# A change to a kernel

A Trainium2 kernel in Tile. Each change is traced through the code before it is run; then its result is given, and at the end why.

## The inputs

From the reference program:

~~~python
D_MODEL = 1024
BATCH = 1
SEQ = 512
DEPTH = 2
GRID_W = 64
CTX_LEN = 256
N_MIXERS = 2
N_HEADS = 16
N_KV_HEADS = 4
HEAD_DIM = 64
GROUP = N_HEADS // N_KV_HEADS
Q_WIDTH = N_HEADS * HEAD_DIM
KV_WIDTH = N_KV_HEADS * HEAD_DIM
WINDOW = 128
BLOCK = 128
SPAN = BLOCK + 2 * WINDOW
ROPE_BASE = 10000.0
AXIS_DIM = HEAD_DIM // 2
FOURIER_GROUPS = 4
FOURIER_GROUP_CH = D_MODEL // FOURIER_GROUPS
D_FF = 2816
N_MOD = 9
LN_EPS = 1e-5
ALPHA = (2.0 * DEPTH) ** 0.25
BETA = (8.0 * DEPTH) ** -0.25
NEG_INF = -1e30
N_ATTN_LAYERS = (DEPTH + N_MIXERS - 1) // N_MIXERS
N_FOURIER_LAYERS = (DEPTH + N_MIXERS - 2) // N_MIXERS
kernel_name = "hybrid_window_sink_gqa_fnet_macaron_deepnorm"
_drawn_inputs = setup_inputs
def setup_inputs(seed: int = 0) -> dict:
    key = jax.random.key(seed)
    ks = jax.random.split(key, 16)
    def nrm(k, shape, s):
        return jax.random.normal(k, shape, jnp.float32) * s
    qkv_w = Q_WIDTH + 2 * KV_WIDTH
    return {
        "x": nrm(ks[0], (BATCH, SEQ, D_MODEL), 1.0),
        "c": nrm(ks[1], (BATCH, D_MODEL), 1.0),
        "ctx": nrm(ks[2], (BATCH, CTX_LEN, D_MODEL), 1.0),
        "c_ctx": nrm(ks[3], (D_MODEL,), 1.0),
        "mod_w": nrm(ks[4], (DEPTH, D_MODEL, N_MOD * D_MODEL), D_MODEL ** -0.5),
        "mod_b": nrm(ks[5], (DEPTH, N_MOD * D_MODEL), 0.02),
        "ln_g": 1.0 + nrm(ks[6], (DEPTH, 3, D_MODEL), 0.02),
        "ln_b": nrm(ks[7], (DEPTH, 3, D_MODEL), 0.02),
        "ffn_wi": nrm(ks[8], (DEPTH, 2, D_MODEL, 2 * D_FF), D_MODEL ** -0.5),
        "ffn_wo": nrm(ks[9], (DEPTH, 2, D_FF, D_MODEL), BETA * D_FF ** -0.5),
        "attn_wqkv": nrm(ks[10], (N_ATTN_LAYERS, D_MODEL, qkv_w), D_MODEL ** -0.5),
        "attn_bqkv": nrm(ks[11], (N_ATTN_LAYERS, qkv_w), 0.02),
        "attn_wo": nrm(ks[12], (N_ATTN_LAYERS, Q_WIDTH, D_MODEL), BETA * Q_WIDTH ** -0.5),
        "attn_sink": nrm(ks[13], (N_ATTN_LAYERS, N_HEADS), 1.0),
        "fourier_wo": nrm(ks[14], (N_FOURIER_LAYERS, D_MODEL, D_MODEL), BETA * D_MODEL ** -0.5),
    }
def setup_inputs(seed=0):
    import zlib
    import numpy as np
    out = dict(_drawn_inputs(seed))
    spreads = {}
    factors = {'mod_b': 4.112, 'attn_bqkv': 8.0, 'attn_sink': 8.0}
    for name, (base, spread) in spreads.items():
        noise = np.random.default_rng([zlib.crc32(name.encode()), seed]).standard_normal(out[name].shape)
        drawn = base * np.exp(spread * noise) if base else spread * noise
        out[name] = __import__('jax').numpy.asarray(drawn.astype(out[name].dtype))
    for name, factor in factors.items():
        out[name] = (out[name] * factor).astype(out[name].dtype)
    return out
~~~

## The kernel

This version passes the check below. Parts that the changes do not touch are left out, as marked.

~~~python
import math
from contextlib import ExitStack
import numpy as np
import concourse.bass as bass
import concourse.tile as tile
from concourse import mybir
from concourse._compat import with_exitstack
F32 = mybir.dt.float32
F32R = mybir.dt.float32r
AF = mybir.ActivationFunctionType
ALU = mybir.AluOpType
P = 128
D = 1024
KC = D // P
SEQ = 512
NT = SEQ // P
CTX = 256
NCT = CTX // P
DFF = 2816
NF = DFF // P
NPAIR = NF
DEPTH = 2
HEADS = 16
KVH = 4
GRP = HEADS // KVH
HD = 64
FG = 4
FCH = D // FG
GRID_W = 64
ALPHA = float((2.0 * DEPTH) ** 0.25)
EPS = 1e-5
NEG = -1e30
RAW_AHEAD = 5
SPLIT_AHEAD = 3
TAIL = 4
HEAD = 6
HEAD_TURN = 2
HEAD_PE = 2
SLOTS = 37
PBUFS = 2
EVAC_DVE = (2,)
CORE_FETCH = 7
CORE_TILES = 5
class Pinned:
    def __init__(self, tc, engine):
        self.tc, self.engine, self.on = tc, engine, False
    def __getattr__(self, name):
        f = getattr(self.engine, name)
        def call(*args, **kw):
            ins = f(*args, **kw)
            if self.on:
                self.tc.keep_in_program_order(ins)
            return ins
        return call
class Engines:
    def __init__(self, tc):
        nc = tc.nc
        self.tensor, self.vector, self.scalar = (Pinned(tc, e) for e in (nc.tensor, nc.vector, nc.scalar))
        self.gpsimd, self.sync = nc.gpsimd, nc.sync
        self.tensor.on = True
    def pin(self, on):
        self.vector.on = self.scalar.on = on
class Emitter:
    def __init__(self, ctx, tc, ins, out):
        self.tc = tc
        self.nc = Engines(tc)
        self.ins = ins
        self.out = out
        self.pool = ctx.enter_context(tc.tile_pool(name="sb", bufs=1))
        self.psum = ctx.enter_context(
            tc.tile_pool(name="ps", bufs=4, space=bass.MemoryType.PSUM)
        )
        self.n = 0
    def name(self, s):
        self.n += 1
        return f"{s}_{self.n}"
    def const(self, shape, dtype, nm):
        return self.pool.tile(shape, dtype, tag=nm, name=nm, bufs=1)
    def slot(self, shape, dtype=F32, nm="s"):
        return self.pool.tile(shape, dtype, tag="slot", name=self.name(nm), bufs=SLOTS)
    def small(self, shape, nm="sm"):
        return self.pool.tile(shape, F32, tag="small", name=self.name(nm), bufs=24)
    def hbuf(self, shape, nm):
        return self.pool.tile(shape, F32R, tag="h", name=self.name(nm), bufs=2)
    def bank2(self, nm="ps"):
        return self.psum.tile([P, 1024], F32, tag="ps", name=self.name(nm), bufs=4)
    def mm(self, out, lhsT, rhs, start, stop):
        self.nc.tensor.matmul(out, lhsT, rhs, start=start, stop=stop)
    def turn(self, out, src):
        self.nc.tensor.transpose(out, src, self.ident)
    def split(self, hi, lo, src):
        self.nc.scalar.copy(hi, src)
        self.nc.vector.tensor_tensor(lo, src, hi.bitcast(F32), ALU.subtract)
    def mm3(self, out, s_hi, s_lo, m_hi, m_lo, start, stop):
        mm = self.mm
        mm(out, s_hi, m_hi, start=start, stop=False)
        mm(out, s_lo, m_hi, start=False, stop=False)
        mm(out, s_hi, m_lo, start=False, stop=stop)
    def plan(self, items):
        self.items = items
        self.raws = {}
        self.parts = {}
        self.n_raw = 0
        self.n_split = 0
        self.row_of = {}
    def load_raw(self, top):
        while self.n_raw < min(top, len(self.items)):
            r = self.slot([P, 1024], F32, "wr")
            self.nc.sync.dma_start(r, self.items[self.n_raw])
            self.raws[self.n_raw] = r
            self.n_raw += 1
    def gate_next(self):
        j = self.n_split
        self.load_raw(j + 1)
        row = self.row_of.pop(j, None)
        if row is not None:
            self.nc.vector.tensor_tensor(self.raws[j], self.raws[j], row, ALU.mult)
    def weights(self, i, ahead=SPLIT_AHEAD):
        top = len(self.items)
        while self.n_split < min(i + ahead + 1, top):
            self.load_raw(max(self.n_split + 1, i + max(RAW_AHEAD, ahead + 2) + 1))
            self.gate_next()
            j = self.n_split
            hi = self.slot([P, 1024], F32R, "wh")
            lo = self.slot([P, 1024], F32R, "wl")
            self.split(hi, lo, self.raws.pop(j))
            self.parts[j] = (hi, lo)
            self.n_split += 1
        return self.parts[i]
    def mod_plan(self, jobs):
        self.jobs = [(l, v, streams, k) for (l, v, streams) in jobs for k in range(KC)]
        self.mraw = {}
        self.n_mraw = 0
        self.n_job = 0
        self.acc = {}
        self.due = []
    def mod_reduce(self, l, v, s, a):
        nc = self.nc
        ps = self.bank2(nm="mp")
        for c in range(KC):
            self.turn(ps[:, c * P : (c + 1) * P], a[:, c * P : (c + 1) * P])
        col = self.col(l, s, v)
        t = self.small([P, KC], "mc")
        nc.vector.tensor_reduce(
            out=t, in_=ps.rearrange("p (c k) -> p c k", c=KC), axis=mybir.AxisListType.X, op=ALU.add
        )
        nc.vector.tensor_tensor(col, t, self.mod_b[l][:, v * KC : (v + 1) * KC], ALU.add)
    def mod_steps(self, n, ahead=2):
        nc = self.nc
        for _ in range(n):
            if self.n_job >= len(self.jobs):
                break
            while self.n_mraw < min(self.n_job + ahead + 1, len(self.jobs)):
                l, v, _, k = self.jobs[self.n_mraw]
                r = self.slot([P, 1024], F32, "mr")
# ... lines 156 to 163 left out
            for s in streams:
                sc = self.silu_c[:, s, k : k + 1]
                if k == 0:
                    a = self.slot([P, 1024], F32, "acc")
                    self.acc[s] = a
                    nc.vector.tensor_scalar(a, r, sc, None, ALU.mult)
                else:
                    a = self.acc[s]
                    nc.vector.scalar_tensor_tensor(a, r, sc, a, ALU.mult, ALU.add)
                if k == KC - 1:
                    self.due.append((self.n_job + 3, (l, v, s, self.acc.pop(s))))
    def mod_finish(self, upto):
        if upto > self.n_job:
            self.mod_steps(upto - self.n_job)
        while self.due:
            self.mod_reduce(*self.due.pop(0)[1])
    def col(self, l, s, v):
        return self.mod[l][s][:, v * KC : (v + 1) * KC]
    def affine_plain(self, l, s, j):
        G = self.small([P, KC], "G")
        self.nc.vector.tensor_scalar(G, self.col(l, s, 3 * j + 1), 1.0, None, ALU.add)
        return G, self.col(l, s, 3 * j)
    def affine_ln(self, l_ln, j_ln, l, s, j):
        nc = self.nc
        at = (l_ln * 3 + j_ln) * KC
        g = self.ln_g[:, at : at + KC]
        b = self.ln_b[:, at : at + KC]
        s1 = self.small([P, KC], "s1")
        G = self.small([P, KC], "G")
        B = self.small([P, KC], "B")
        nc.vector.tensor_scalar(s1, self.col(l, s, 3 * j + 1), 1.0, None, ALU.add)
        nc.vector.tensor_tensor(G, g, s1, ALU.mult)
        nc.vector.tensor_tensor(B, b, s1, ALU.mult)
        nc.vector.tensor_tensor(B, B, self.col(l, s, 3 * j), ALU.add)
        return G, B
    def gate_row(self, l, s, j, scale):
        nc = self.nc
        g = self.col(l, s, 3 * j + 2)
        ps = self.bank2(nm="gp")
        row = self.slot([P, 1024], F32, "gr")
        for c in range(KC):
            self.turn(
                ps[:, c * P : (c + 1) * P], g[:, c : c + 1].broadcast_to([P, P]))
        nc.scalar.activation(row, ps, AF.Copy, scale=scale)
        return row
    def fold(self, row, w0, n):
        for f in range(n):
            self.row_of[w0 + f] = row
    def ln_rows(self, l, j):
        rows = []
        for nm in ("ln_g_row", "ln_b_row"):
            r = self.slot([P, 1024], F32, nm)
            self.nc.sync.dma_start(r, self.ins[nm][l * 3 + j : l * 3 + j + 1].broadcast_to([P, D]))
            rows.append(r)
        return rows
    def norm_stage(self, st, t):
# ... lines 220 to 223 left out
        for h in range(2):
            sl = slice(h * 512, (h + 1) * 512)
            if "gate" in st:
                nc.vector.tensor_tensor(z[:, sl], y[:, sl], st["gate"][:, sl], ALU.mult)
                nc.vector.scalar_tensor_tensor(z[:, sl], x[:, sl], ALPHA, z[:, sl], ALU.mult, ALU.add)
            else:
                nc.vector.scalar_tensor_tensor(z[:, sl], x[:, sl], ALPHA, y[:, sl], ALU.mult, ALU.add)
            nc.vector.bn_stats(stats[:, h, :], z[:, sl])
        mv = self.small([P, 2], "mv")
        nc.vector.bn_aggr(mv, stats.rearrange("p a b -> p (a b)"))
        ve = self.small([P, 1], "ve")
        nc.vector.tensor_scalar(ve, mv[:, 1:2], EPS, None, ALU.add)
        rs = self.small([P, 1], "rs")
        nc.gpsimd.tensor_tensor(rs, ve, self.mhalf[:, 0:1], ALU.pow)
        if st["affine"] is None:
            st["n"][t] = (z, mv, rs)
            return
        nm = self.small([P, 1], "nm")
        nc.vector.scalar_tensor_tensor(nm, mv[:, 0:1], -1.0, rs, ALU.mult, ALU.mult)
        nc.scalar.activation(z, z, AF.Identity, bias=nm, scale=rs)
        st["n"][t] = z
    def flip_stage(self, st, t):
        nc = self.nc
        n = st["n"][t]
        G, B = st["affine"]
        ps = self.bank2(nm="tp")
        for c in range(KC):
            self.turn(ps[:, c * P : (c + 1) * P], n[:, c * P : (c + 1) * P])
        ht = self.slot([P, KC, P], F32, "ht")
        for c in range(KC):
            src = ps[:, c * P : (c + 1) * P]
            if c < KC // 2:
                nc.scalar.activation(ht[:, c], src, AF.Identity, bias=B[:, c : c + 1], scale=G[:, c : c + 1])
            else:
                nc.vector.tensor_scalar(ht[:, c], src, G[:, c : c + 1], B[:, c : c + 1], ALU.mult, ALU.add)
        for (hi, lo, k0, k1) in st["h"]:
            sl = slice(t * P, (t + 1) * P)
            self.split(hi[:, :, sl], lo[:, :, sl], ht[:, k0:k1])
    def keep_stage(self, st, t):
        nc = self.nc
        g, b = st["rows"]
        n, x = st["n"].pop(t), st["x"][t]
        nc.pin(True)
        nc.vector.tensor_tensor(x, n, g, ALU.mult)
        nc.vector.tensor_tensor(x, x, b, ALU.add)
        nc.pin(False)
    def out_stage(self, st, t):
        nc = self.nc
        g, b = st["rows"]
        (z, mv, rs), x = st["n"].pop(t), st["x"][t]
        for h in range(2):
            sl = slice(h * 512, (h + 1) * 512)
            nc.vector.scalar_tensor_tensor(z[:, sl], z[:, sl], mv[:, 0:1], g[:, sl], ALU.subtract, ALU.mult)
            nc.vector.scalar_tensor_tensor(x[:, sl], z[:, sl], rs, b[:, sl], ALU.mult, ALU.add)
            nc.sync.dma_start(self.out[t * P : (t + 1) * P, sl], x[:, sl])
    def ffn_up(self, pairs, h, N, quota, us, first=None, halves=False, late=None, held=None):
        nc = self.nc
        per = 1024 // N
        held = held or {}
        def ops(k):
            for hi, lo, k0, k1 in h:
                if k0 <= k < k1:
                    return hi[:, k - k0], lo[:, k - k0]
        def products(p, ps, sl):
            for half in range(2):
                if pairs[p][half] is None:
                    continue
                w_hi, w_lo = self.weights(pairs[p][half])
                o = ps[:, half * 512 + sl.start : half * 512 + sl.stop]
                for k in range(KC):
                    ws = slice(k * P, (k + 1) * P)
                    hh, hl = ops(k)
                    self.mm3(o, w_hi[:, ws], w_lo[:, ws], hh[:, sl], hl[:, sl], k == 0, k == KC - 1)
        def gated(p, ps):
            if p % per == 0:
                us.append(self.slot([P, per, N], F32, "u"))
            u = us[-1][:, p % per]
            sg = self.slot([P, N], F32, "sg")
            nc.scalar.activation(sg, ps[:, :N], AF.Silu)
            nc.vector.tensor_tensor(u, ps[:, 512 : 512 + N], sg, ALU.mult)
        p_late = NPAIR - 2
        p_first = 2
        start = self.n_job
        for p in range(NPAIR):
            if p == 0 and halves:
                for q in range(p_first):
                    held[q] = self.bank2(nm="up")
                    products(q, held[q], slice(0, N // 2))
                    if q == 0:
                        first[0]()
                for q in range(p_first):
                    products(q, held[q], slice(N // 2, N))
            elif p == 1 and first is not None and not halves:
                first[0]()
            if p == p_first + 1 and first is not None:
                first[1]()
            if p == p_late:
                late()
            if p in held:
                ps = held.pop(p)
                if not halves or p >= p_first:
                    products(p, ps, slice(0, N))
            else:
                ps = self.bank2(nm="up")
                products(p, ps, slice(0, N))
            gated(p, ps)
            if quota and p < p_late:
                goal = start + -(-quota * (p + 1) // p_late)
                self.mod_steps(goal - self.n_job)
    def project(self, w0, nf, stat, st, ntok, mid=None, keep=True):
        mm = self.mm
        st["y"] = {}
        st["n"] = {}
        ss = {}
        def one(f, t, halfs=(0, 1)):
            w_hi, w_lo = self.parts[w0 + f]
            s_hi, s_lo = ss[f]
            if t not in st["y"]:
                st["y"][t] = self.bank2(nm="y")
            y = st["y"][t]
            sl = slice(t * P, (t + 1) * P)
            for i, (s, w) in enumerate(((s_hi, w_hi), (s_hi, w_lo), (s_lo, w_hi))):
                for half in halfs:
                    cs = slice(half * 512, (half + 1) * 512)
                    mm(y[:, cs], s[:, sl], w[:, cs], start=(f == 0 and i == 0), stop=(f == nf - 1 and i == 2))
        body = nf - TAIL
        for f in range(body):
            self.weights(w0 + f, ahead=max(SPLIT_AHEAD, min(TAIL + 4, SPLIT_AHEAD + f - (body - 6))))
            ss[f] = stat(f)
            if f == body // 2 and mid is not None:
                mid()
            for t in range(ntok):
                one(f, t)
            self.parts.pop(w0 + f)
        for f in range(body, nf):
            self.weights(w0 + f, ahead=nf + 3 - f)
            ss[f] = stat(f)
        flips = []
        for t in range(ntok):
            for half in range(2):
                for f in range(body, nf):
                    one(f, t, (half,))
            self.norm_stage(st, t)
            if st["affine"] is None:
                self.out_stage(st, t)
                continue
            flips.append(t)
            if t > 0:
                self.flip_stage(st, flips.pop(0))
        for f in range(body, nf):
            self.parts.pop(w0 + f)
        def flip():
            self.flip_stage(st, flips.pop(0))
        def keeps():
            if keep:
                for t in range(ntok):
                    self.keep_stage(st, t)
        return flip, keeps
    def halves_of(self, us, N, count=NF):
        per = 1024 // N
        cache = {}
        def stat(f):
            i = f // per
            if i not in cache:
                n = min(per, count - i * per)
                hi = self.slot([P, per, N], F32R, "uh")
                lo = self.slot([P, per, N], F32R, "ul")
                self.split(hi[:, :n], lo[:, :n], us[i][:, :n])
                cache[i] = (hi, lo)
            hi, lo = cache[i]
            return hi[:, f % per], lo[:, f % per]
        return stat
    def new_h(self, nm):
        hi = self.hbuf([P, KC, SEQ], nm + "h")
        lo = self.hbuf([P, KC, SEQ], nm + "l")
        return [(hi, lo, 0, KC)]
    def half_step(self, ups, down, h, x, N, l, s, j, nxt, quota, first=None, halves=False, held=None, mid=None, out_h=None, keep=True, fold=True):
        us = []
        stat = self.halves_of(us, N)
        st = {}
        def late():
            self.mod_finish(self.n_job)
            gate = self.gate_row(l, s, j, 0.5)
            if fold:
                self.fold(gate, down, NF)
            else:
                st["gate"] = gate
            stat(0)
        self.ffn_up(ups, h, N, quota, us, first=first, halves=halves, late=late, held=held)
        st["x"] = x() if callable(x) else x
        def middle():
            if mid is not None:
                mid()
            if keep:
                st["rows"] = self.ln_rows(l, j)
        st["affine"] = None if nxt is None else self.affine_ln(l, j, nxt[0], s, nxt[1])
        if nxt is not None:
            st["h"] = out_h() if out_h is not None else self.new_h("h")
        rest = self.project(down, NF, stat, st, N // P, mid=middle, keep=keep)
        return rest, st
    def head(self):
        nc = self.nc
        ins = self.ins
        sync = nc.sync
        h = self.new_h("h0")
        hi, lo = h[0][0], h[0][1]
        banks = [self.bank2(nm="up") for _ in range(3)]
        scratch = self.bank2(nm="ms")
        G = self.const([P, KC], F32, "G0")
        raws, xts, ws = {}, {}, {}
        def load(k):
            raws[k] = []
            for i in range(2):
                r = self.slot([P, 4, 256], F32, "m0")
                sync.dma_start(r, ins["mod_head"][k, i])
                raws[k].append(r)
            if k % 2 == 0:
                xts[k // 2] = self.slot([P, 2, SEQ], F32, "xt")
                sync.dma_start(xts[k // 2], ins["xT"][k // 2])
            ws[k] = self.slot([P, HEAD * P], F32, "wr")
            sync.dma_start(ws[k], ins["wi_head"][k])
        accs = {}
        n_dve = KC - HEAD_PE
        def gather(k, part):
# ... lines 448 to 451 left out
            for i in range(cut if part else 0, n_dve if part else cut):
                r = raws[k][i // 4][:, i % 4]
                sc = self.silu_c[:, 0, i : i + 1]
                a = acc[:, i % 2]
                if i < 2:
                    nc.vector.tensor_scalar(a, r, sc, None, ALU.mult)
                else:
                    nc.vector.scalar_tensor_tensor(a, r, sc, a, ALU.mult, ALU.add)
            if part == 1:
                nc.vector.tensor_tensor(acc[:, 0], acc[:, 0], acc[:, 1], ALU.add)
        def reduce(k):
            at = (k % 2) * 512
            acc = accs.pop(k)
            for j in range(2):
                o = scratch[:, at + j * 256 + P : at + j * 256 + P + 1]
                for i in range(n_dve, KC):
                    self.mm(o, raws[k][i // 4][:, i % 4, j * P : (j + 1) * P], self.silu_c[:, 0, i : i + 1], i == n_dve, i == KC - 1)
            for j in range(2):
                self.turn(scratch[:, at + j * 256 : at + j * 256 + P], acc[:, 0, j * P : (j + 1) * P])
        def columns(k):
            at = (k % 2) * 512
            t = self.small([P, 2], "mc")
            nc.vector.tensor_reduce(
                out=t, in_=scratch[:, at : at + 512].rearrange("p (c k) -> p c k", c=2)[:, :, : P + (HEAD_PE > 0)],
                axis=mybir.AxisListType.X, op=ALU.add,
            )
            cols = slice(k, k + KC + 1, KC)
            nc.vector.tensor_tensor(mod[:, cols], t, self.mod_b[0][:, cols], ALU.add)
            nc.vector.tensor_scalar(G[:, k : k + 1], mod[:, KC + k : KC + k + 1], 1.0, None, ALU.add)
        parts = {}
        def w_split(k):
            wh = self.slot([P, HEAD * P], F32R, "wh")
            wl = self.slot([P, HEAD * P], F32R, "wl")
            nc.scalar.copy(wh, ws[k])
            (nc.vector.tensor_tensor(wl, ws[k], wh.bitcast(F32), ALU.subtract))
            parts[k] = (wh, wl)
        def h_split(k):
            src = xts[k // 2][:, k % 2]
            nc.scalar.activation(src, src, AF.Identity, bias=mod[:, k : k + 1], scale=G[:, k : k + 1])
            nc.scalar.copy(hi[:, k], src)
            (nc.vector.tensor_tensor(lo[:, k], src, hi[:, k].bitcast(F32), ALU.subtract))
        def products(k, m0, m1):
            wh, wl = parts[k]
            for m in range(m0, m1):
                cs = slice(m * P, (m + 1) * P)
                o = banks[m // 2][:, (m % 2) * 512 : (m % 2 + 1) * 512]
                self.mm3(o, wh[:, cs], wl[:, cs], hi[:, k], lo[:, k], k == 0, k == KC - 1)
# ... lines 499 to 529 left out
    def constants(self):
        nc, ins, sync = self.nc, self.ins, self.nc.sync
        self.ident = self.const([P, P], F32, "ident")
        sync.dma_start(self.ident, ins["ident"])
        self.mhalf = self.const([P, 1], F32, "mhalf")
        nc.vector.memset(self.mhalf, -0.5)
        self.mod_b, self.mod = [], []
        for l in range(DEPTH):
            b = self.const([P, 9 * KC], F32, f"mod_b{l}")
            sync.dma_start(b, ins["mod_b"][l])
            self.mod_b.append(b)
            self.mod.append([self.const([P, 9 * KC], F32, f"mod{l}_{s}") for s in range(2 if l == 0 else 1)])
    def run(self):
# ... lines 543 to 551 left out
        def add(*aps):
            at = len(items)
            items.extend(aps)
            return at
        def ffn_items(i, head=0):
            ups = []
            for p in range(NPAIR):
                pair = []
                for s in range(2):
                    pair.append(None if 2 * p + s < head else add(wi[i, p, s]))
                ups.append(tuple(pair))
            return ups, add(*[wo[i, f] for f in range(NF)])
# ... lines 564 to 569 left out
        w_l2 = ffn_items(2)
        w_t1 = add(ins["dft1"])
        w_t2 = add(*[ins["dft2"][i] for i in range(4)])
        w_fo = add(*[ins["fourier_wo"][k] for k in range(KC)])
# ... lines 574 to 580 left out
        h, held = self.head()
# ... lines 582 to 586 left out
        def load_x():
            for t in range(NT):
                r = self.slot([P, D], F32, "x")
                sync.dma_start(r, ins["x"][t])
                x.append(r)
            return x
        ch = []
        def ctx_input():
            cxt = []
            for i in range(2):
                r = self.slot([P, 4, CTX], F32, "cxt")
                sync.dma_start(r, ins["ctxT"][i])
                cxt.append(r)
            G, B = self.affine_plain(0, 1, 0)
            for i in range(2):
                hi = self.slot([P, 4, CTX], F32R, "chh")
                lo = self.slot([P, 4, CTX], F32R, "chl")
                for k in range(4):
                    kk = 4 * i + k
                    src = cxt[i][:, k]
                    nc.vector.tensor_scalar(src, src, G[:, kk : kk + 1], B[:, kk : kk + 1], ALU.mult, ALU.add)
                self.split(hi, lo, cxt[i])
                ch.append((hi, lo, 4 * i, 4 * i + 4))
        rest, st = self.half_step(
            w_l0[0], w_l0[1], h, load_x, SEQ, 0, 0, 0, (0, 1), 5 * KC, held=held, mid=ctx_input
        )
        h1 = st["h"]
        def load_cx():
            cx = []
            for t in range(NCT):
                r = self.slot([P, D], F32, "cx")
                sync.dma_start(r, ins["ctx"][t])
                cx.append(r)
            return cx
        def ctx_h():
            return [
                (self.slot([P, 4, CTX], F32R, "c2h"), self.slot([P, 4, CTX], F32R, "c2l"), 4 * i, 4 * i + 4)
                for i in range(2)
            ]
        rest, st = self.half_step(
            w_c0[0], w_c0[1], ch, load_cx, CTX, 0, 1, 0, (0, 1), 3 * KC, first=rest, out_h=ctx_h, keep=False, fold=False
        )
        self.fold(self.gate_row(0, 0, 1, 1.0), w_ao, KC)
        oT = self.attention(w_kv, w_q, w_ao, h1, st["h"], rest)
        st = dict(x=x)
        st["affine"] = self.affine_ln(0, 1, 0, 0, 2)
        st["h"] = self.new_h("h")
        def rows_01():
            st["rows"] = self.ln_rows(0, 1)
        rest = self.project(w_ao, KC, self.halves_of(oT, SEQ, KC), st, NT, mid=rows_01)
        rest, st = self.half_step(
            w_l1[0], w_l1[1], st["h"], x, SEQ, 0, 0, 2, (1, 0), 5 * KC, first=rest, halves=True
        )
        rest, st = self.half_step(
            w_l2[0], w_l2[1], st["h"], x, SEQ, 1, 0, 0, (1, 1), 5 * KC, first=rest, halves=True
        )
        self.fold(self.gate_row(1, 0, 1, 1.0), w_fo, KC)
        fT = self.fourier(w_t1, w_t2, w_fo, st["h"], rest)
        st = dict(x=x)
        st["affine"] = self.affine_ln(1, 1, 1, 0, 2)
        st["h"] = self.new_h("h")
        keeps = rest[1]
        def rows_11():
            keeps()
            st["rows"] = self.ln_rows(1, 1)
        rest = self.project(w_fo, KC, self.halves_of(fT, SEQ, KC), st, NT, mid=rows_11)
        rest, st = self.half_step(
            w_l3[0], w_l3[1], st["h"], x, SEQ, 1, 0, 2, None, 0, first=rest, halves=True
        )
    def rope(self, src, tab_c, tab_s, nh):
        nc = self.nc
        ab = self.slot([P, 2, nh * HD], F32, "ra")
        a, b = ab[:, 0], ab[:, 1]
        s3 = src.rearrange("p (h d) -> p h d", d=HD)
        nc.vector.tensor_tensor(
            a.rearrange("p (h d) -> p h d", d=HD), s3,
            tab_c.unsqueeze(1).broadcast_to([P, nh, HD]), ALU.mult,
        )
        s5 = src.rearrange("p (h a t d) -> p h a t d", h=nh, a=2, t=2)
        b5 = b.rearrange("p (h a t d) -> p h a t d", h=nh, a=2, t=2)
        t4 = tab_s.rearrange("p (a t d) -> p a t d", a=2, t=2)
        for i in range(2):
            nc.vector.tensor_tensor(
                b5[:, :, :, i], s5[:, :, :, 1 - i],
                t4[:, :, i].unsqueeze(1).broadcast_to([P, nh, 2, HD // 4]), ALU.mult,
            )
        nc.vector.tensor_tensor(a, a, b, ALU.add)
        return a
    def attention(self, w_kv, w_q, w_ao, h1, ch, rest):
# ... lines 676 to 678 left out
        mm = self.mm
        tabs = self.slot([P, 4, NT, HD], F32, "rope")
        sync.dma_start(tabs, ins["rope"])
        bkv = self.slot([P, 512], F32, "bkv")
        sync.dma_start(bkv, ins["b_qkv"][:, D:].broadcast_to([P, 512]))
        def h_ops(t, k):
            for hi, lo, k0, k1 in (h1 if t < NT else ch):
                if k0 <= k < k1:
                    c = (t if t < NT else t - NT) * P
                    return hi[:, k - k0, c : c + P], lo[:, k - k0, c : c + P]
        KX = [self.slot([P, 2, SEQ], F32R, f"K{g}") for g in range(KVH)]
        KC_ = [self.slot([P, 2, 2, CTX], F32R, f"KC{g}") for g in range(KVH // 2)]
        V = []
        def kv_post(tp, ps):
            V.append(self.slot([P, 2, KVH, 2 * HD], F32, "V"))
            kv = self.slot([P, 2, 512], F32, "kvb")
            for tt in range(2):
                nc.vector.tensor_tensor(kv[:, tt], ps[:, tt * 512 : (tt + 1) * 512], bkv, ALU.add)
            kks = []
            for tt in range(2):
                t = 2 * tp + tt
                kr = kv[:, tt, :256]
                if t < NT:
                    kr = self.rope(kr, tabs[:, 0, t], tabs[:, 1, t], KVH)
                kk2 = self.slot([P, 2, KVH, 2, HD], F32, "kk2")
                k4 = kr.rearrange("p (h d) -> p h d", d=HD)
                for r in range(2):
                    nc.scalar.copy(kk2[:, 0, :, r].bitcast(F32R), k4)
                for r in range(2):
                    nc.vector.tensor_tensor(kk2[:, 1, :, r], k4, kk2[:, 0, :, r], ALU.subtract)
                kks.append(kk2)
            for tt in range(2):
                v4 = kv[:, tt, 256:512].rearrange("p (h d) -> p h d", d=HD).unsqueeze(2)
                nc.scalar.copy(
                    V[tp][:, tt].rearrange("p h (r d) -> p h r d", r=2), v4.broadcast_to([P, KVH, 2, HD])
                )
            return tp, kks
        def kv_flip(tp, kks, tt):
            t = 2 * tp + tt
            flip = self.bank2(nm="kt")
            for g in range(KVH):
                for part in range(2):
                    self.turn(
                        flip[:, (g * 2 + part) * P : (g * 2 + part + 1) * P],
                        kks[tt][:, part, g].rearrange("p r d -> p (r d)"),
                    )
            for g in range(KVH):
                src = flip[:, g * 256 : (g + 1) * 256].rearrange("p (r q) -> p r q", r=2)
                if t < NT:
                    dst = KX[g][:, :, t * P : (t + 1) * P]
                else:
                    dst = KC_[g // 2][:, g % 2, :, (t - NT) * P : (t - NT + 1) * P]
                nc.scalar.copy(dst, src)
        Q = {}
        def q_bias(tp, i, ps):
            qb = self.slot([P, 2, 512], F32, "qb")
            for tt in range(2):
                nc.vector.tensor_tensor(
                    qb[:, tt], ps[:, tt * 512 : (tt + 1) * 512], bq[:, i * 512 : (i + 1) * 512], ALU.add
                )
            return tp, i, qb, {}
        def q_rope(tp, i, qb, q2s, tt):
            t = 2 * tp + tt
            qr = self.rope(qb[:, tt], tabs[:, 2, t], tabs[:, 3, t], 8)
            q2 = self.slot([P, 8, 2, HD], F32, "q2")
            src = qr.rearrange("p (h d) -> p h d", d=HD)
            nc.scalar.copy(q2[:, :, 0].bitcast(F32R), src)
            nc.vector.tensor_tensor(q2[:, :, 1], src, q2[:, :, 0], ALU.subtract)
            q2s[tt] = q2
        def q_post(tp, i, ps):
            q = q_bias(tp, i, ps)
            for tt in range(2):
                q_rope(*q, tt)
            return q
        def q_flip(tp, i, qb, q2s, tt):
            flip = self.bank2(nm="qt")
            for j in range(8):
                self.turn(flip[:, j * P : (j + 1) * P], q2s[tt][:, j].rearrange("p r d -> p (r d)"))
            q = self.slot([P, 8, P], F32R, "Q")
            nc.scalar.copy(q, flip.rearrange("p (j q) -> p j q", q=P))
            Q[2 * tp + tt, i] = q
        bq = None
        def group(tp, w0, last=False, between=None):
            ps = self.bank2(nm="qkv")
            for tt in range(2):
                for kp in range(KC // 2):
                    w_hi, w_lo = self.weights(w0 + kp, ahead=3 - kp + (kp if last and tt else 0))
                    for kk in range(2):
                        k = 2 * kp + kk
                        ws = slice(kk * 512, (kk + 1) * 512)
                        s_hi, s_lo = h_ops(2 * tp + tt, k)
                        self.mm3(
                            ps[:, tt * 512 : (tt + 1) * 512], s_hi, s_lo, w_hi[:, ws], w_lo[:, ws],
                            k == 0, k == KC - 1,
                        )
                if tt == 0 and between is not None:
                    between()
            if last:
                self.weights(w0 + 3, ahead=4)
            return ps
        flip, keeps = rest
        nc.pin(True)
        ps = group(0, w_kv)
        flip()
        k0 = kv_post(0, ps)
        ps = group(1, w_kv, between=lambda: kv_flip(*k0, 0))
        kv_flip(*k0, 1)
        k1 = kv_post(1, ps)
        ps = group(2, w_kv, last=True, between=lambda: kv_flip(*k1, 0))
        kv_flip(*k1, 1)
        bq = self.slot([P, D], F32, "bq")
        sync.dma_start(bq, ins["b_qkv"][:, :D].broadcast_to([P, D]))
        k2 = kv_post(2, ps)
        ps = group(0, w_q[0], between=lambda: kv_flip(*k2, 0))
        kv_flip(*k2, 1)
        q00 = q_post(0, 0, ps)
        ps = group(1, w_q[0], last=True, between=lambda: q_flip(*q00, 0))
        q_flip(*q00, 1)
        q10 = q_post(1, 0, ps)
        mask = self.slot([P, 896], F32, "mask")
        sync.dma_start(mask, ins["mask"])
        sink = self.const([P, HEADS], F32, "sink")
        sync.dma_start(sink, ins["sink"].broadcast_to([P, HEADS]))
        oT = []
        def scores(g, b):
            lo_t, hi_t = max(b - 1, 0), min(b + 1, NT - 1)
            nw = (hi_t - lo_t + 1) * P
            win = [KX[g][:, part, lo_t * P : lo_t * P + nw] for part in range(2)]
            cx = [KC_[g // 2][:, g % 2, part] for part in range(2)]
            w_t = list(range(lo_t, hi_t + 1))
            c_t = list(range(NT, NT + NCT))
            segs = [(cx, CTX), (win, nw)] if b == NT - 1 else [(win, nw), (cx, CTX)]
            keys = c_t + w_t if b == NT - 1 else w_t + c_t
            total = nw + CTX
            m0 = {0: 384, NT - 1: 0}.get(b, 256)
            c0 = 512 - segs[0][1]
            mx, nm, sm, es = (self.small([P, GRP], x) for x in ("mx", "nm", "sum", "es"))
            pr = self.pool.tile([P, GRP, 640], F32, tag="p", name=self.name("p"), bufs=PBUFS)
            s_l = [pr[:, j, :total] for j in range(GRP)]
            def expo(j):
                hd = g * GRP + j
                nc.vector.tensor_scalar(nm[:, j : j + 1], mx[:, j : j + 1], -1.0, None, ALU.mult)
                nc.scalar.activation(s_l[j], s_l[j], AF.Exp, bias=nm[:, j : j + 1], accum_out=sm[:, j : j + 1])
                if j % 2 == 1:
                    pair = slice(j - 1, j + 1)
                    nc.vector.tensor_tensor(es[:, pair], sink[:, hd - 1 : hd + 1], nm[:, pair], ALU.add)
                    nc.scalar.activation(es[:, pair], es[:, pair], AF.Exp)
            for j in range(GRP):
                hd = g * GRP + j
                q = Q[b, hd // 8][:, hd % 8]
                ps = self.bank2(nm="s")
                off = c0
                for (kp, n) in segs:
                    o = ps[:, off : off + n]
                    mm(o, q, kp[0], start=True, stop=False)
                    mm(o, q, kp[1], start=False, stop=True)
                    off += n
                nc.vector.tensor_tensor_reduce(
# ... lines 837 to 868 left out
        def values(g, b, keys, pT, o):
            nk = len(keys)
            if o is None:
                o = self.bank2(nm="o")[:, :512]
            for i, kt in enumerate(keys):
                mm(o, V[kt // 2][:, kt % 2, g], pT[i], start=(i == 0), stop=(i == nk - 1))
            tok = slice(b * P, (b + 1) * P)
            for r in range(2):
                rs = slice(r * HD, (r + 1) * HD)
                src = o[rs].rearrange("p (c r q) -> p c r q", c=2, r=2)[:, :, r]
                nc.scalar.copy(oT[g][rs, :, tok], src)
# ... lines 880 to 886 left out
        for n, (g, b) in enumerate(steps):
# ... lines 888 to 891 left out
            if b == 0 and g > 0:
                oT.append(self.slot([P, 2, SEQ], F32, "oT"))
            if n + 2 < len(steps):
                due.append(scores(*steps[n + 2]))
            if 0 < n < 5:
                q_flip(*(q01 if n < 3 else q11), (n - 1) % 2)
            if fetch:
                self.weights(self.n_split, ahead=0)
            values(*t)
            if n == 0:
                q11 = q_bias(1, 1, ps1)
            if n < 4:
                q_rope(*(q01 if n < 2 else q11), n % 2)
        nc.pin(False)
        return oT
    def fourier(self, w_t1, w_t2, w_fo, h, rest):
        nc = self.nc
        hi, lo = h[0][0], h[0][1]
        half = FCH // 2
        nq = half * 2 + 2
        t1h, t1l = self.weights(w_t1)
        ab = {}
        nyq = self.slot([P, NT, P], F32, "nyq")
        nc.vector.memset(nyq, 0.0)
        ab = {}
        nc.pin(True)
        for t in range(NT):
            pss = []
            for gp in range(FG // 2):
                ps = self.bank2(nm="ab")
                pss.append(ps)
                for gg in range(2):
                    for kk in range(2):
                        k = 4 * gp + 2 * gg + kk
                        ts = slice(t * P, (t + 1) * P)
                        cs = slice(kk * 512, kk * 512 + nq)
                        self.mm3(
                            ps[:, gg * 512 : gg * 512 + nq], hi[:, k, ts], lo[:, k, ts],
                            t1h[:, cs], t1l[:, cs], kk == 0, kk == 1,
                        )
            if t == 1:
                rest[0]()
            for gp in range(FG // 2):
                if t % 2 == 0:
                    ab[gp, t // 2] = (
                        self.slot([P, 2, 2, 2 * half], F32R, "ah"), self.slot([P, 2, 2, 2 * half], F32R, "al"),
                    )
                ah, al = ab[gp, t // 2]
                p3 = pss[gp].rearrange("p (g c) -> p g c", g=2)
                at = 64 * gp
                nc.scalar.copy(nyq[:, t, at : at + 33 : 32], p3[:, :, 2 * half])
                self.split(ah[:, t % 2], al[:, t % 2], p3[:, :, : 2 * half])
        ny = (self.slot([P, NT, P], F32R, "nyh"), self.slot([P, NT, P], F32R, "nyl"))
        self.split(ny[0], ny[1], nyq)
        t2 = [self.weights(w_t2 + i, ahead=3 - i) for i in range(4)]
        zero = self.slot([1, 256], F32, "zero")
        nc.vector.memset(zero, 0.0)
        nh = SEQ // 2
        n2 = nh + 2
        def along(o, part, ops):
            for t in range(NT):
                th, tl = t2[2 * part + t // 2]
                cs = slice((t % 2) * 512, (t % 2) * 512 + n2)
                s_hi, s_lo = ops(t)
                self.mm3(o, s_hi, s_lo, th[:, cs], tl[:, cs], t == 0, t == NT - 1)
        XX = self.pool.tile([P, FG, 2, SEQ], F32, tag="h", name=self.name("X"), bufs=2)
        banks = []
        for gr in range(FG):
            ps = self.bank2(nm="f")
            banks.append(ps)
            for part in range(2):
                cs = slice(part * half, (part + 1) * half)
                def ops(t):
                    ah, al = ab[gr // 2, t // 2]
                    return ah[:, t % 2, gr % 2, cs], al[:, t % 2, gr % 2, cs]
                along(ps[:, part * 512 : part * 512 + n2], part, ops)
            qs = self.slot([P, nh], F32, "qs")
            nc.scalar.copy(qs, ps[:, 512 : 512 + nh])
            X = XX[:, gr]
            for i, (near, far) in enumerate(((ALU.subtract, ALU.add), (ALU.add, ALU.subtract))):
                nc.vector.tensor_tensor(X[:, i, :nh], ps[:, :nh], qs, near)
                nc.vector.tensor_tensor(X[:, i, nh + 1 :], ps[:, nh - 1 : 0 : -1], qs[:, nh - 1 : 0 : -1], far)
            nc.scalar.copy(X[:, :, nh : nh + 1], ps[:, nh : nh + 1].unsqueeze(1).broadcast_to([P, 2, 1]))
            self.weights(w_fo + gr, ahead=0)
        pn = self.bank2(nm="pn")
        along(pn[:, :n2], 0, lambda t: (ny[0][:, t], ny[1][:, t]))
        for gr in range(FG):
            row = pn[32 * gr : 32 * gr + 1]
            nc.scalar.copy(XX[0:1, gr, 1, : nh + 1], row[:, : nh + 1])
            nc.vector.tensor_tensor(XX[0:1, gr, 1, nh + 1 :], row[:, nh - 1 : 0 : -1], zero[:, : nh - 1], ALU.add)
        nc.pin(False)
        return [XX[:, gr] for gr in range(FG)]
@with_exitstack
def kernel_body(ctx: ExitStack, tc: tile.TileContext, ins, out):
    Emitter(ctx, tc, ins, out).run()
def _constants():
    i = np.arange(P)
    a = np.zeros((P, P), np.float32)
    nxt = np.where(i[None, :] <= i[:, None], 0.0, NEG).astype(np.float32)
    prv = np.where(i[None, :] >= i[:, None], 0.0, NEG).astype(np.float32)
    z2 = np.zeros((P, 256), np.float32)
    mask = np.concatenate([z2, prv, a, nxt, z2], axis=1)
    axis = HD // 2
    tok = np.arange(SEQ)
    inv = (np.float32(10000.0) ** (-np.arange(0, axis, 2, dtype=np.float32) / np.float32(axis))).astype(np.float32)
    row = (tok // GRID_W).astype(np.float32)
    col = (tok % GRID_W).astype(np.float32)
    tc, tsn = [], []
    for pos in (row, col):
        ang = (pos[:, None] * inv).astype(np.float32).astype(np.float64)
        c, s = np.cos(ang), np.sin(ang)
        tc += [c, c]
        tsn += [-s, s]
# ... lines 1005 to 1007 left out
    rope = np.stack([tc, tsn, tc * sc, tsn * sc])
    rope = rope.reshape(4, NT, P, HD).transpose(2, 0, 1, 3)
    def dft(n):
        j = np.arange(n)
        ang = 2.0 * np.pi * ((j[:, None] * j[None, :]) % n) / n
        return np.cos(ang) / math.sqrt(n), np.sin(ang) / math.sqrt(n)
    half = FCH // 2
    c1, s1 = dft(FCH)
    t1 = np.zeros((FCH, 512))
    t1[:, :half] = c1[:, :half]
    t1[:, half : 2 * half] = s1[:, :half]
    t1[:, 2 * half] = c1[:, half]
    t1 = t1.reshape(2, P, 512).transpose(1, 0, 2)
    nh = SEQ // 2
    t2 = np.zeros((2, SEQ, 512))
    for i, tab in enumerate(dft(SEQ)):
        t2[i, :, : nh + 1] = tab[:, : nh + 1]
    t2 = t2.reshape(2, 2, 2, P, 512).transpose(0, 1, 3, 2, 4)
    return {
# ... lines 1027 to 1034 left out
    def cols(a):
        n = a.shape[0]
        return a.reshape(n, -1, P).transpose(0, 2, 1)
# ... lines 1038 to 1057 left out
    first = m["wi"][0].reshape(2 * NF, P, KC, P)[:HEAD]
# ... lines 1059 to 1070 left out
def kernel(**inputs):
# ... lines 1072 to 1075 left out
    for name, a in _layout(inputs).items():
        arrays[f"in_{name}_dram"] = a
        aps[name] = nc.dram_tensor(f"in_{name}_dram", a.shape, mybir.dt.from_np(a.dtype), kind="ExternalInput").ap()
    out = nc.dram_tensor("out_0_dram", (SEQ, D), F32, kind="ExternalOutput").ap()
# ... lines 1080 to 1084 left out
~~~

## The check

Each version is built for the chip and then run in the instruction-level simulator with its race detector on. The run must end, and the outputs must be finite and agree with the reference within bounds. A version can fail by a data race, a semaphore race, a deadlock, NaN or inf, wrong values, a read of memory that it has not written, or a refusal by the build. The simulator fills memory that was never written with NaN and refuses most reads of bytes that still belong to an earlier tile. Tile gives a tile its slot at its first write; tiles of one tag take their slots in the order in which the code first writes them, while other ready work may be reordered; a deadlock over slots is found when the kernel is built.

## Change 1, to the kernel above

~~~diff
--- before.py
+++ after.py
@@ -38,7 +38,7 @@
 HEAD_PE = 2
 SLOTS = 37
 PBUFS = 2
-EVAC_DVE = (2,)
+EVAC_DVE = ()
 CORE_FETCH = 7
 CORE_TILES = 5
 class Pinned:
@@ -114,7 +114,7 @@
         self.load_raw(j + 1)
         row = self.row_of.pop(j, None)
         if row is not None:
-            self.nc.vector.tensor_tensor(self.raws[j], self.raws[j], row, ALU.mult)
+            self.nc.gpsimd.tensor_tensor(self.raws[j], self.raws[j], row, ALU.mult)
     def weights(self, i, ahead=SPLIT_AHEAD):
         top = len(self.items)
         while self.n_split < min(i + ahead + 1, top):
@@ -249,16 +249,20 @@
         ps = self.bank2(nm="tp")
         for c in range(KC):
             self.turn(ps[:, c * P : (c + 1) * P], n[:, c * P : (c + 1) * P])
+        half = KC // 2
         ht = self.slot([P, KC, P], F32, "ht")
         for c in range(KC):
             src = ps[:, c * P : (c + 1) * P]
-            if c < KC // 2:
+            if c < half:
                 nc.scalar.activation(ht[:, c], src, AF.Identity, bias=B[:, c : c + 1], scale=G[:, c : c + 1])
             else:
                 nc.vector.tensor_scalar(ht[:, c], src, G[:, c : c + 1], B[:, c : c + 1], ALU.mult, ALU.add)
-        for (hi, lo, k0, k1) in st["h"]:
-            sl = slice(t * P, (t + 1) * P)
-            self.split(hi[:, :, sl], lo[:, :, sl], ht[:, k0:k1])
+        sl = slice(t * P, (t + 1) * P)
+        for k in range(0, KC, half):
+            for (hi, lo, k0, k1) in st["h"]:
+                a, b = max(k0, k), min(k1, k + half)
+                if a < b:
+                    self.split(hi[:, a - k0 : b - k0, sl], lo[:, a - k0 : b - k0, sl], ht[:, a:b])
     def keep_stage(self, st, t):
         nc = self.nc
         g, b = st["rows"]
@@ -397,7 +401,7 @@
         hi = self.hbuf([P, KC, SEQ], nm + "h")
         lo = self.hbuf([P, KC, SEQ], nm + "l")
         return [(hi, lo, 0, KC)]
-    def half_step(self, ups, down, h, x, N, l, s, j, nxt, quota, first=None, halves=False, held=None, mid=None, out_h=None, keep=True, fold=True):
+    def half_step(self, ups, down, h, x, N, l, s, j, nxt, quota, first=None, halves=False, held=None, mid=None, out_h=None, keep=True, fold=True, more=None):
         us = []
         stat = self.halves_of(us, N)
         st = {}
@@ -408,6 +412,8 @@
                 self.fold(gate, down, NF)
             else:
                 st["gate"] = gate
+            if more is not None:
+                self.fold(self.gate_row(*more[0], 1.0), more[1], KC)
             stat(0)
         self.ffn_up(ups, h, N, quota, us, first=first, halves=halves, late=late, held=held)
         st["x"] = x() if callable(x) else x
@@ -638,9 +644,8 @@
             w_l1[0], w_l1[1], st["h"], x, SEQ, 0, 0, 2, (1, 0), 5 * KC, first=rest, halves=True
         )
         rest, st = self.half_step(
-            w_l2[0], w_l2[1], st["h"], x, SEQ, 1, 0, 0, (1, 1), 5 * KC, first=rest, halves=True
+            w_l2[0], w_l2[1], st["h"], x, SEQ, 1, 0, 0, (1, 1), 5 * KC, first=rest, halves=True, more=((1, 0, 1), w_fo)
         )
-        self.fold(self.gate_row(1, 0, 1, 1.0), w_fo, KC)
         fT = self.fourier(w_t1, w_t2, w_fo, st["h"], rest)
         st = dict(x=x)
         st["affine"] = self.affine_ln(1, 1, 1, 0, 2)
@@ -649,7 +654,7 @@
         def rows_11():
             keeps()
             st["rows"] = self.ln_rows(1, 1)
-        rest = self.project(w_fo, KC, self.halves_of(fT, SEQ, KC), st, NT, mid=rows_11)
+        rest = self.project(w_fo, KC, fT, st, NT, mid=rows_11)
         rest, st = self.half_step(
             w_l3[0], w_l3[1], st["h"], x, SEQ, 1, 0, 2, None, 0, first=rest, halves=True
         )
@@ -779,8 +784,8 @@
         flip, keeps = rest
         nc.pin(True)
         ps = group(0, w_kv)
+        k0 = kv_post(0, ps)
         flip()
-        k0 = kv_post(0, ps)
         ps = group(1, w_kv, between=lambda: kv_flip(*k0, 0))
         kv_flip(*k0, 1)
         k1 = kv_post(1, ps)
@@ -941,6 +946,10 @@
                 at = 64 * gp
                 nc.scalar.copy(nyq[:, t, at : at + 33 : 32], p3[:, :, 2 * half])
                 self.split(ah[:, t % 2], al[:, t % 2], p3[:, :, : 2 * half])
+            if t == 1:
+                self.weights(w_t2 + 3, ahead=0)
+            elif t > 1:
+                self.weights(w_fo + t - 2, ahead=0)
         ny = (self.slot([P, NT, P], F32R, "nyh"), self.slot([P, NT, P], F32R, "nyl"))
         self.split(ny[0], ny[1], nyq)
         t2 = [self.weights(w_t2 + i, ahead=3 - i) for i in range(4)]
@@ -955,10 +964,11 @@
                 s_hi, s_lo = ops(t)
                 self.mm3(o, s_hi, s_lo, th[:, cs], tl[:, cs], t == 0, t == NT - 1)
         XX = self.pool.tile([P, FG, 2, SEQ], F32, tag="h", name=self.name("X"), bufs=2)
-        banks = []
+        stat = self.halves_of([XX[:, gr] for gr in range(FG)], SEQ, KC)
+        pn = self.bank2(nm="pn")
+        along(pn[:, :n2], 0, lambda t: (ny[0][:, t], ny[1][:, t]))
         for gr in range(FG):
             ps = self.bank2(nm="f")
-            banks.append(ps)
             for part in range(2):
                 cs = slice(part * half, (part + 1) * half)
                 def ops(t):
@@ -972,15 +982,13 @@
                 nc.vector.tensor_tensor(X[:, i, :nh], ps[:, :nh], qs, near)
                 nc.vector.tensor_tensor(X[:, i, nh + 1 :], ps[:, nh - 1 : 0 : -1], qs[:, nh - 1 : 0 : -1], far)
             nc.scalar.copy(X[:, :, nh : nh + 1], ps[:, nh : nh + 1].unsqueeze(1).broadcast_to([P, 2, 1]))
-            self.weights(w_fo + gr, ahead=0)
-        pn = self.bank2(nm="pn")
-        along(pn[:, :n2], 0, lambda t: (ny[0][:, t], ny[1][:, t]))
-        for gr in range(FG):
             row = pn[32 * gr : 32 * gr + 1]
-            nc.scalar.copy(XX[0:1, gr, 1, : nh + 1], row[:, : nh + 1])
-            nc.vector.tensor_tensor(XX[0:1, gr, 1, nh + 1 :], row[:, nh - 1 : 0 : -1], zero[:, : nh - 1], ALU.add)
+            nc.scalar.copy(X[0:1, 1, : nh + 1], row[:, : nh + 1])
+            nc.vector.tensor_tensor(X[0:1, 1, nh + 1 :], row[:, nh - 1 : 0 : -1], zero[:, : nh - 1], ALU.add)
+            if gr > 0:
+                stat(2 * gr - 2)
         nc.pin(False)
-        return [XX[:, gr] for gr in range(FG)]
+        return stat
 @with_exitstack
 def kernel_body(ctx: ExitStack, tc: tile.TileContext, ins, out):
     Emitter(ctx, tc, ins, out).run()
~~~

### Trace

1. The hunks in order.
   - `EVAC_DVE` becomes empty; its use is in unprinted lines.
   - `gate_next`: the in-place weight multiply moves from VectorE to GpSimd (tag `slot`).
   - `flip_stage`: the hi/lo split is cut into two k halves.
   - `half_step`: `more` makes `late()` build a second gate row (one `slot`, one bank) and fold it onto `w_fo`; the later fold in `run` goes.
   - `project(w_fo, ...)` takes `fT` as `stat`.
   - `attention`: `kv_post(0, ps)` moves ahead of `flip()`.
   - `fourier`: weight splits move into the t loop, `pn` moves ahead of the f banks, the row-0 writes move into the gr loop, and `stat` is called there.

2. `EVAC_DVE = ()`: its reader is left out. An empty tuple would take the other evacuation engine, but the printed lines do not settle it.

3. Is the GpSimd multiply legal? `self.raws[j]` and `row` are both `slot` tiles, which are in SBUF; `row` was evacuated from PSUM by `nc.scalar.activation(row, ps, AF.Copy, ...)`. The Trainium skill's GPSIMD page bars PSUM operands and gives elementwise work as legal though slower. The split that reads `raws[j]` is a tracked dependency on the same tile, so Tile emits the wait. Closed.

4. `flip_stage`: with one entry (0, 8), k=0 gives a,b = 0,4 and k=4 gives 4,8. With ctx entries (0,4) and (4,8), k=0 matches only the first with hi[:, 0:4], and k=4 only the second with a-k0 = 0, b-k0 = 4. Every k is written once; `G, B` are not shadowed by lower-case `a, b`. Closed.

5. `more=((1, 0, 1), w_fo)`: does col(1, 0, 5) exist in `late()`? The goal at p = 19 is start + ceil(quota·20/20) = start + 40, and `mod_finish(self.n_job)` reduces everything due before the row is made. No job runs between `late()` and the old fold, so the same columns exist at both places. The rows are keyed by item number, and `w_fo` items are split only in `fourier`. Values close; the row now lives through the down projection as one more slot.

6. `attention`: `kv_post(0, ps)` reads the bank of group 0, which is already filled. `flip()` fills the last ctx tile, which group 2 reads after. Order is kept; the slot use there is around 30. Closed.

7. `fourier`, values. `pn` reads `ny`, written by the split before it, and `t2`. In trip gr, X gets the whole rows first, then partition 0 of part 1 is overwritten from `pn`, and `stat(2 * gr - 2)` reads group gr-1, complete by then; the project call makes group 3. Banks: `pn` plus three f banks is 4; the f bank of trip 3 reuses that of trip 0, whose readers do not wait on it. Closed.

8. `fourier`, slots: SLOTS = 37. What lives on entry? x: 4, touched again by `keep_stage`. The normalised tiles z in `st["n"]`: 4, until `keeps()`, which runs in `rows_11`. Their allocation is in left-out lines of `norm_stage`; [P, 1024] F32 tiles have room only in `slot`, since 37 slots of 4 KiB, 32 KiB of `h` and 20 KiB of `p` already take 200 of about 208 KiB. `ln_rows`: 2. The w_fo gate row: 1. That is 11.

9. Weights on entry. The down project's first tail call has f = nf-4, ahead = 7: it splits through w0+nf+3 and loads raws through w0+nf+5. So t1 and t2[0..2] are split (8 slots), with raws t2[3] and fo0 left (2). Total 21; `nyq` makes 22.

10. Does this count fit the version that passes? There, after the t loop and the t2 splits: 11 + t2 8 + ab 8 + ny 2 + raws 2 + zero 1 = 32. The fo0 split in trip gr=0 loads four more raws (36), then hi 37 and lo 38. The lo waits, but the matmuls of gr=1 finish with `ab[0, *]` and release 4 slots without needing any slot. So the tight fit resolves and the count is consistent with passing.

11. Changed loop, t=0: `ah`, `al` for two gp, 26. t=1: `ht` comes and goes. `self.weights(w_t2 + 3, ahead=0)` calls load_raw to w_t2+9 = fo0..fo4, +4; hi and lo +2; raw t2[3] frees: 31.

12. t=2: four more ab tiles, 35. `self.weights(w_fo + 0, ahead=0)` loads fo5 (36), hi 37, lo 38. Does it close? The matmuls of t=3 read t1h and t1l last, are on TensorE, need only two banks already evacuated, and no slot. t1 gives back 2. It closes. After it: 11 + t2 8 + ab 8 + nyq 1 + fo0 parts 2 + raws fo1..fo5 5 = 35.

13. t=3: `self.weights(w_fo + 1, ahead=0)` has i+6 = w_fo+7 as its bound, so load_raw brings fo6: 36. hi of fo1: 37. lo of fo1 needs a 38th slot. What can be released before lo is written?
   - raw fo1: its last reader is the subtraction that writes this same lo.
   - `nyq`: its last reader is `self.split(ny[0], ny[1], nyq)`, whose outputs are slot tiles first written after lo.
   - the eight ab and eight t2 tiles: last read by the f matmuls, which follow `pn` on the pinned TensorE order; `pn` reads `ny`, which has no slot yet.
   - fo0's parts, raws fo2..fo6 and the gate row: used up by later splits or `project(w_fo)`.
   - x, z and the two rows: held until `keeps()` in that project.
   t1 is already spent. No holder can let go without a later tile of the same tag.

14. Could lo be postponed behind the others? Tiles of one tag are first written in code order, so `ny` cannot pass it; the vector and scalar work is pinned too. The old place of these splits, in the gr loop, had the ab releases in front; the new one has none. Thus the wait closes on itself: lo needs a slot, slots need the f matmuls, those need `pn`, that needs `ny`, and `ny` comes after lo.

15. Weighing: the hunks on the gate multiply, `flip_stage`, `more` and the kv order close. The fo1 split at t=3 needs 38 of 37 slots on every schedule, and no value is reached past it. The one inference is that z sits in `slot`, supported by the space and by the passing version's fit. The forecast is a slot deadlock found while the kernel is built.

Verdict before the run: it deadlocks (chance of passing: 12 in 100).

### Result

The version deadlocked.

~~~text
DeadlockException: Deadlock detected!
Tile wl_1981_12903 (needed by I-12905, InstTensorTensor from kernel.py::50) is waiting for a slot of tag 'slot' of pool 'sb' (bufs=37); all of that tag's slots are held by ah_1954_12748, ah_1956_12753, ah_1970_12850, ah_1972_12855, al_1955_12749, al_1957_12754, al_1971_12851, al_1973_12856, gr_1801_11706, ln_b_row_1869_12169, ln_g_row_1868_12167, nyq_1951_12720, wh_1907_12422, wh_1913_12458, wh_1915_12462, wh_1966_12820, wh_1975_12863, wh_1980_12902, wl_1908_12423, wl_1914_12459, wl_1916_12463, wl_1967_12821, wl_1976_12864, wr_1962_12812, wr_1963_12814, wr_1964_12816, wr_1965_12818, wr_1974_12 [cut]
If the tiles on a line above must be live at the same time, raise bufs= for their tag or give some of them another tag.
  line 1088, in kernel: with tile.TileContext(nc) as tc:
~~~

## Trying a fix

Steps 13 and 14 found it: wl_1981 is the lo of fo1 split at t=3, wh_1980 its hi, nyq_1951 the unread row buffer; the holder list is cut. A repair must free two slots for ny; dropping only that split does so.

~~~diff
--- before.py
+++ after.py
@@ -949,6 +949,6 @@
             if t == 1:
                 self.weights(w_t2 + 3, ahead=0)
-            elif t > 1:
-                self.weights(w_fo + t - 2, ahead=0)
+            elif t == 2:
+                self.weights(w_fo, ahead=0)
         ny = (self.slot([P, NT, P], F32R, "nyh"), self.slot([P, NT, P], F32R, "nyl"))
         self.split(ny[0], ny[1], nyq)
~~~

Without the fo1 split and its fo6 raw, 35 slots remain. The two ny tiles make 37, nyq returns one for zero, and pn then frees both ny tiles. The gr loop fits as ab[0, *] drains. The output project now splits fo1 onward itself and peaks near 36, with finished parts released by its matmuls. The main risk is a fault hidden behind this deadlock, or a left-out line that shifts a count. Chance of passing: 83 in 100.

The patched version passed the check.

The pass bears out the cause; the patched version was not run on a chip. The patch cures the fault. It gives up only the early fo1 split and the early load of raw fo6; the fo0 split at t=2 stays, and `project` splits fo1 onward. By the same count, moving the fo1 split into the gr loop, after the gr=1 matmuls, would also leave `ny` its two slots; that was not run. The peak "near 36" stays a count, and no hunk was tested alone.

## Why change 1 failed

The rule is that tiles of one tag are first written in code order, so a split that waits for a slot cannot be passed by the `ny` tiles that lead to its release; the stated check gives it. Before the change, `ny` was already written when the `w_fo` splits came, and the gr=1 matmuls could free four `ab` tiles without needing any further slot.

On a chip. The build stops while the instructions are being ordered, so no program exists and nothing reaches a chip.

The trace in hindsight. Steps 13 and 14 decided it, and the totals of steps 8 to 13 hold. Step 9 names the wrong call: the last body call (f = nf-5, ahead = 8) already splits through w0+nf+3 and loads raws through w0+nf+5, so the first tail call finds nothing left to split; the totals are the same. Step 14's "had the ab releases in front" is wrong for fo0: its split came before the gr=1 matmuls in the code, and was saved because those need no slot, as step 10 says. Step 8 rested on left-out lines of `norm_stage` for the four normalised tiles; the printed holders, with six raws in all, leave exactly eight, which fits four x and four such tiles. Step 5's "split only in `fourier`" is wrong, since `project(w_fo, ...)` splits the later items; what it needed is that none is split before `fourier`, and that holds. Step 2 on `EVAC_DVE` rested on left-out lines; the "around 30" of step 6 was a rough count. The patched version's pass shows neither to be a fault. No second fault showed.

To carry over. When first writes of a tag move ahead of the code that frees its slots, add up the live tiles of the tag at each of them, prefetched tiles included. Where the sum exceeds the slots, check whether enough holders can be freed without the waiting tile or one that is first written after it.
